# A change to a kernel

A Trainium2 kernel in raw Bass for eight cores. Each change is traced through the code before it is run; then its result is given, and at the end why.

## The inputs

From the reference program:

~~~python
D_MODEL = 1024
BATCH = 1
SEQ = 512
DEPTH = 1
MEM_LEN = 256
MEM_HEADS = 4
MEM_HEAD_DIM = D_MODEL // 8
RET_HEADS = 4
RET_QK_DIM = D_MODEL // 8
RET_V_DIM = D_MODEL // 4
RET_CHUNK = 128
ROPE_BASE = 10000.0
POOL_WINDOWS = (2, 4, 8, 16)
POOL_GROUP = D_MODEL // 8
POOL_WIDTH = POOL_GROUP * len(POOL_WINDOWS)
FFN_HIDDEN = 4 * D_MODEL
N_BRANCHES = 3
EPS = 1e-6
RET_QK_W = RET_HEADS * RET_QK_DIM
RET_V_W = RET_HEADS * RET_V_DIM
MEM_Q_W = MEM_HEADS * MEM_HEAD_DIM
COL_SIZES = (RET_QK_W, RET_QK_W, RET_V_W, RET_V_W, POOL_WIDTH, MEM_Q_W, N_BRANCHES * D_MODEL)
COL_SPLITS = tuple(int(s) for s in np.cumsum(COL_SIZES)[:-1])
IN_PROJ_W = int(sum(COL_SIZES))
kernel_name = "hybrid_retention_pool_memory_encoder"
_drawn_inputs = setup_inputs
def setup_inputs(seed: int = 0) -> dict:
    key = jax.random.key(seed)
    ks = jax.random.split(key, 20)
    f32 = jnp.float32
    def dense(k, shape, fan_in):
        return jax.random.normal(k, shape, f32) * (fan_in ** -0.5)
    base = 1.0 - 2.0 ** (-5.0 - jnp.arange(RET_HEADS, dtype=f32))
    base_logit = jnp.log(base) - jnp.log1p(-base)
    decay_logit = base_logit[None, None, :] + 0.05 * jax.random.normal(ks[3], (DEPTH, 2, RET_HEADS), f32)
    return {
        "x": jax.random.normal(ks[0], (BATCH, SEQ, D_MODEL), f32),
        "mem": jax.random.normal(ks[1], (BATCH, MEM_LEN, D_MODEL), f32),
        "w_in": dense(ks[2], (DEPTH, D_MODEL, IN_PROJ_W), D_MODEL),
        "ret_decay_logit": decay_logit,
        "w_ret_o": dense(ks[4], (DEPTH, RET_V_W, D_MODEL), RET_V_W),
        "w_pool_grp": dense(ks[5], (DEPTH, len(POOL_WINDOWS), POOL_GROUP, POOL_GROUP), POOL_GROUP),
        "pool_scale": 1.0 + 0.1 * jax.random.normal(ks[6], (DEPTH, POOL_WIDTH), f32),
        "w_pool_o": dense(ks[7], (DEPTH, POOL_WIDTH, D_MODEL), POOL_WIDTH),
        "w_mem_kv": dense(ks[8], (DEPTH, D_MODEL, 2 * MEM_Q_W), D_MODEL),
        "w_mem_o": dense(ks[9], (DEPTH, MEM_Q_W, D_MODEL), MEM_Q_W),
        "w_out": dense(ks[10], (DEPTH, D_MODEL, D_MODEL), D_MODEL),
        "w_ff1": dense(ks[11], (DEPTH, D_MODEL, FFN_HIDDEN), D_MODEL),
        "w_ff2": dense(ks[12], (DEPTH, FFN_HIDDEN, D_MODEL), FFN_HIDDEN),
        "norm1_g": 1.0 + 0.05 * jax.random.normal(ks[13], (DEPTH, D_MODEL), f32),
        "norm2_g": 1.0 + 0.05 * jax.random.normal(ks[14], (DEPTH, D_MODEL), f32),
        "mem_norm_g": 1.0 + 0.05 * jax.random.normal(ks[15], (D_MODEL,), f32),
        "final_norm_g": 1.0 + 0.05 * jax.random.normal(ks[16], (D_MODEL,), f32),
    }
def setup_inputs(seed=0):
    import zlib
    import numpy as np
    out = dict(_drawn_inputs(seed))
    spreads = {}
    factors = {'mem_norm_g': 8.0, 'pool_scale': 4.135, 'norm2_g': 3.112}
    for name, (base, spread) in spreads.items():
        noise = np.random.default_rng([zlib.crc32(name.encode()), seed]).standard_normal(out[name].shape)
        drawn = base * np.exp(spread * noise) if base else spread * noise
        out[name] = __import__('jax').numpy.asarray(drawn.astype(out[name].dtype))
    for name, factor in factors.items():
        out[name] = (out[name] * factor).astype(out[name].dtype)
    return out
~~~

## The kernel

This version passes the check below. Parts that the changes do not touch are left out, as marked.

~~~python
from contextlib import ExitStack
import numpy as np
import concourse.bass as bass
from concourse import mybir
FP32 = mybir.dt.float32
FP32R = mybir.dt.float32r
ALU = mybir.AluOpType
ACT = mybir.ActivationFunctionType
AX = mybir.AxisListType
CORES = 8
P = 128
D = 1024
S = 512
TOK = S // CORES
KD = D // P
TT = S // P
M = 256
MT = M // P
HEADS = 4
VD = 256
HALF = D // 2
POOL_WINDOWS = (2, 4, 8, 16)
HALO = max(POOL_WINDOWS) // 2
NEAR = TOK + 2 * HALO
OWN = slice(HALO, HALO + TOK)
HIDDEN = 4 * D
FF_GROUPS = HIDDEN // D
EPS = 1e-6
QK_SCALE = float(P) ** -0.5
BLOCK = 2048
RING = 10
CHUNKS = 3
KB = 1024
SBUF_BASE, SBUF_END = 16512, 229344
STAGES, BLOCKS = {}, 0
# ... lines 36 to 38 left out
    STAGES[_name] = (BLOCKS, _count)
    BLOCKS += _count
BANK_USES = ([f"xt{t}{c}" for t in range(TT) for c in range(2)] + [f"k{i}" for i in range(HEADS)]
             + ["qm", "gate_r", "qmT"] + [f"mt{t}{c}" for t in range(MT) for c in range(2)] + ["gate_p"]
             + [f"mk{i}" for i in range(HEADS)] + ["sT0", "sT1", "pool", "ms", "gate_m", "g"]
             + [f"G{q}" for q in range(4)] + ["eT", "mix", "vx", "vy", "yT"] + [f"am{q}" for q in range(4)]
             + ["o_pool", "retT", "ax", "ay", "o_ret", "attT", "o_mem0", "o_mem1", "mrgT0", "out0", "mrgT1", "out1", "x1T0",
# ... lines 46 to 48 left out
BANK_OF = {name: (n % 8, n // 8) for n, name in enumerate(BANK_USES)}
KEY_STAGES = ("k", "mk")
BY_BLOCKS = {"vx": "v", "vy": "v", "ax": "mv", "ay": "mv", "o_mem1": "o_mem", "out1": "out"}
KEY_BLOCKS = [n for stage in KEY_STAGES for n in range(STAGES[stage][0], sum(STAGES[stage]))]
def used_count(n):
    return n + 1 - sum(b <= n for b in KEY_BLOCKS)
def encoder_kernel(nc, x_rot, x_half, mem, stream, params, ident_d, cos_d, sin_d, dist_d, band_d, pair_d,
                   grp_d, gain_rows_d, sel_d, out):
    ctx = ExitStack()
    with ctx:
        top = [SBUF_BASE]
        def at(name, offset, width, dtype=FP32, parts=P):
            assert offset + 4 * width <= SBUF_END, name
            return nc.alloc_sbuf_tensor_at(name, [parts, width], dtype, offset=offset)
        def sb(name, width, dtype=FP32, parts=P):
            offset = -(-top[0] // 32) * 32
            top[0] = offset + 4 * width
            return at(name, offset, width, dtype, parts)
        def region(kb):
            here = [top[0]]
            top[0] += kb * KB
            end = top[0]
            def placed(name, width, dtype=FP32, parts=P):
                offset, here[0] = here[0], here[0] + 4 * width
                assert here[0] <= end, name
                return at(name, offset, width, dtype, parts)
            def again():
                here[0] = end - kb * KB
            return placed, again
        def sem(name):
            return ctx.enter_context(nc.semaphore(name))
        def tiles(t, width):
            return t[:, :].rearrange("p (k s) -> p k s", s=width)
        def r32(ap):
            return ap.bitcast(FP32)
        ring = [sb(f"ring{s}", BLOCK) for s in range(RING)]
        placed, again = region(16)
        x_nat = tiles(placed("x_nat", TT * D), D)
# ... lines 87 to 89 left out
        mem_hi, mem_lo = tiles(mr_hi, D), tiles(mr_lo, D)
# ... lines 91 to 93 left out
        row_hi, row_lo = tiles(hr_hi, D), tiles(hr_lo, D)
# ... lines 95 to 101 left out
        mem_nat = tiles(placed("mem_nat", MT * D), D)
# ... lines 103 to 107 left out
        GT = tiles(placed("GT", KD * 256), 256)
# ... lines 109 to 117 left out
        qm_nat = placed("qm_nat", S)
        q_swap, q_cos, q_sin = (placed(n, HEADS * TOK) for n in ("q_swap", "q_cos", "q_sin"))
        again()
        pool_nat, expo, scores = placed("pool_nat", S), placed("expo", S), placed("scores", 2 * S)
        mixT, swish, o_nat, att_nat = placed("mixT", 256), placed("swish", S), placed("o_nat", S), placed("att_nat", 256)
# ... lines 123 to 125 left out
        junk = placed("square_junk", D)
        again()
        decay = placed("decay", TT * HEADS * TOK)
# ... lines 129 to 132 left out
        ident, pair = sb("ident", P), sb("pair", P)
        par = sb("params", 3 * KD + 4 + 2 * HEADS)
        g1, g_mem, g2 = (par[:, KD * j:KD * (j + 1)] for j in range(3))
        pscale, logit = par[:, 3 * KD:3 * KD + 4], par[:, 3 * KD + 4:]
        tiny = sb
        ssq, msq, rms = tiny("ssq", 8), tiny("msq", 8), tiny("rms", 8)
        minus_half = tiny("minus_half", 8)
        lg_work, exp_abs, lg_z, lg_z2, log_g = (tiny(n, 8) for n in ("lg_work", "exp_abs", "lg_z", "lg_z2", "log_g"))
        row_max, row_sum, row_inv = tiny("row_max", 2), tiny("row_sum", 2), tiny("row_inv", 2)
        stats, moments = tiny("stats", 12), tiny("moments", 4)
# ... lines 143 to 145 left out
        bank = [ctx.enter_context(nc.psum_tensor(f"bank{b}", [P, S], FP32)) for b in range(8)]
        raw_in = [sem(f"raw_in{s}") for s in range(RING)]
        rows_in = [sem(f"rows_in{s}") for s in range(TT + MT)]
        params_in, ident_in, rope_in, dist_in = sem("params_in"), sem("ident_in"), sem("rope_in"), sem("dist_in")
# ... lines 150 to 154 left out
        scores_set, scores_rounded, rope_set = sem("scores_set"), sem("scores_rounded"), sem("rope_set")
        bank_full = [sem(f"bank_full{b}") for b in range(8)]
        bank_free = [sem(f"bank_free{b}") for b in range(8)]
        consts_set = sem("consts_set")
        squares_summed, msq_set, rms_set, normed = (sem(n) for n in ("squares_summed", "msq_set", "rms_set", "normed"))
        hT_ready, near_ready, memT_ready = sem("hT_ready"), sem("near_ready"), sem("memT_ready")
        logit_abs, logit_exp, log_decay_set, decay_set = (sem(n) for n in ("logit_abs", "logit_exp", "log_decay_set",
                                                                           "decay_set"))
        halves_swapped, sin_done, kT_ready = sem("halves_swapped"), sem("sin_done"), sem("kT_ready")
        qm_copied, q_swapped, q_sin_done, qT_ready = (sem(n) for n in ("qm_copied", "q_swapped", "q_sin_done",
                                                                       "qT_ready"))
# ... lines 166 to 168 left out
        pool_copied, mixT_ready, yT_ready = sem("pool_copied"), sem("mixT_ready"), sem("yT_ready")
        sig_set = sem("sig_set")
# ... lines 171 to 178 left out
        def psum(name):
            return bank[BANK_OF[name][0]]
        def free_sem(name):
            return bank_free[BANK_OF[name][0]]
        def full(name):
            stage = BY_BLOCKS.get(name, name)
            if stage in STAGES:
                first, count = STAGES[stage]
                return block_used, used_count(first + count - 1)
            if name[0] == "k":
                return keys_done, int(name[1]) + 1
            if name[:2] == "mk":
                return mem_keys_done, int(name[2]) + 1
            b = BANK_OF[name][0]
            counted = [u for u in BANK_USES if BANK_OF[u][0] == b and u not in STAGES and u not in BY_BLOCKS
                       and u[0] != "k" and u[:2] != "mk"]
            return bank_full[b], counted.index(name) + 1
        def by_gain(gain, k0, k1, width):
            return gain[:, k0:k1].unsqueeze(2).broadcast_to([P, k1 - k0, width])
        block = ctx.enter_context(nc.Block())
        @block.sync
        def _(sp):
            def load_blocks(stage):
                first, count = STAGES[stage]
                for n in range(first, first + count):
                    if n >= RING:
                        old = n - RING
                        if old in KEY_BLOCKS:
                            sp.wait_ge(chunks_split, 4 * (KEY_BLOCKS.index(old) + 1))
                        else:
                            sp.wait_ge(block_used, used_count(old))
                    whole = D if n == BLOCKS - 1 else BLOCK
                    sp.dma_start(ring[n % RING][:, 0:whole], stream[n][:, 0:whole]).then_inc(raw_in[n % RING], 16)
                    if whole < BLOCK:
                        sp.dma_start(ring[n % RING][:, whole:], stream[n][:, whole:]).then_inc(tail_in, 16)
            sp.dma_start(x_nat[:, 0, :], x_rot[0:P, :]).then_inc(rows_in[0], 16)
            sp.dma_start(ident[:, :], ident_d).then_inc(ident_in, 16)
            sp.dma_start(par[:, :], params).then_inc(params_in, 16)
            for t in range(1, TT):
                sp.dma_start(x_nat[:, t, :], x_rot[t * P:(t + 1) * P, :]).then_inc(rows_in[t], 16)
            load_blocks("k")
            sp.dma_start(dist[:, :], dist_d).then_inc(dist_in, 16)
            sp.dma_start(cos[0:P // 2, :], cos_d).then_inc(rope_in, 16)
            sp.dma_start(sin[P // 2:P, :], sin_d).then_inc(rope_in, 16)
            load_blocks("qm")
            for t in range(MT):
                sp.dma_start(mem_nat[:, t, :], mem[t * P:(t + 1) * P, :]).then_inc(rows_in[TT + t], 16)
            for dst, src in ((band[0:NEAR, :], band_d), (grp[:, :], grp_d), (pair[:, :], pair_d)):
                sp.dma_start(dst, src).then_inc(late_in, 16)
            for stage in list(STAGES)[2:]:
                if stage == "out":
                    sp.wait_ge(GT_ready, 4)
                    for dst, src in ((xh[:, :], x_half), (gain_rows[:, :], gain_rows_d), (sel[:, :], sel_d)):
                        sp.dma_start(dst, src).then_inc(final_in, 16)
                load_blocks(stage)
            for c in range(2):
                cols = slice(c * HALF // 2, (c + 1) * HALF // 2)
                sp.wait_ge(y_ready[c], 1)
                sp.dma_start(out[:, cols], y[:, cols]).then_inc(stored, 16)
            sp.wait_ge(stored, 32)
        LATE, FINAL = 3 * 16, 3 * 16
        def chunk_free(q):
            if q % KD == KD - 1:
                return keys_done, HEADS
            return chunk_used, q + 1 - q // KD
        @block.tensor
        def _(pe):
            def open_bank(name):
                b, uses = BANK_OF[name]
                if uses:
                    pe.wait_ge(bank_free[b], uses)
            def block_in(n):
                pe.wait_ge(raw_in[n % RING], 16 * (n // RING + 1))
                return ring[n % RING]
            def project(stage, lhs, blocks=None):
                first, count = STAGES[stage]
                dst = psum(stage)
                for b in range(count) if blocks is None else blocks:
                    if b == 0:
                        open_bank(stage)
                    w = block_in(first + b)
                    for kk in range(2):
                        k = 2 * b + kk
                        if first + b == BLOCKS - 1 and kk:
                            pe.wait_ge(tail_in, 16)
                        for half in range(2):
                            c = kk * D + half * HALF
                            last = pe.matmul(dst[half * TOK:(half + 1) * TOK, :], lhs(k), w[:, c:c + HALF],
                                             start=k == 0, stop=k == 2 * count - 1)
                    last.then_inc(block_used, 1)
# ... lines 269 to 285 left out
            def transpose_halves(name, src, first, tiles):
                open_bank(name)
                for c in range(tiles):
                    cols = slice((first + c) * P, (first + c + 1) * P)
                    last = pe.transpose(psum(name)[:, c * P:(c + 1) * P], src[:, cols], ident[:, :])
                last.then_inc(full(name)[0], 1)
            def halves_of(tile):
                return lambda j: tile[:, j * TOK:(j + 1) * TOK]
            def own(k):
                return hN[:, k, OWN]
            def three(dst, wh, wl, xh, xl, first, last):
                pe.matmul(dst, wh, xh, start=first, stop=False)
                pe.matmul(dst, wh, xl, start=False, stop=False)
                return pe.matmul(dst, wl, xh, start=False, stop=last)
            def keys(stage, x_hi, x_lo, width, done):
                for i in range(HEADS):
                    open_bank(f"{stage}{i}")
                for k in range(KD):
                    q = KEY_STAGES.index(stage) * KD + k
                    pe.wait_ge(chunks_split, q + 1)
                    for i in range(HEADS):
                        c = (q % CHUNKS) * S + i * P
                        last = three(psum(f"{stage}{i}")[:, 0:width], wk_hi[:, c:c + P], wk_lo[:, c:c + P],
                                     x_hi[:, k, :], x_lo[:, k, :], k == 0, k == KD - 1)
                        if k == KD - 1:
                            last.then_inc(done, 1)
                    if k < KD - 1:
                        last.then_inc(chunk_used, 1)
# ... lines 314 to 325 left out
                            last = pe.matmul(psum(uses[i])[half * TOK:(half + 1) * TOK, 0:width], lhs(k, head),
                                             w[:, c:c + width], start=k == 0, stop=k == KD - 1)
                    last.then_inc(block_used, 1)
            def turn_rows(kind, t, rows, s):
                pe.wait_ge(normed, s + 1)
                for c in range(2):
                    name = f"{kind}{t}{c}"
                    open_bank(name)
                    for j in range(4):
                        f = (4 * c + j) * P
                        last = pe.transpose(psum(name)[:, j * P:(j + 1) * P], rows[:, t, f:f + P], ident[:, :])
                    last.then_inc(full(name)[0], 1)
            pe.wait_ge(ident_in, 16)
            for t in range(TT):
                turn_rows("xt", t, x_nat, t)
            pe.wait_ge(hT_ready, 2 * TT)
            keys("k", hT_hi, hT_lo, S, keys_done)
            pe.wait_ge(near_ready, 1)
            project("qm", own)
            project("gate_r", own)
            pe.wait_ge(qm_copied, 1)
            transpose_halves("qmT", qm_nat, 0, 4)
            for t in range(MT):
                turn_rows("mt", t, mem_nat, TT + t)
            project("gate_p", own)
            pe.wait_ge(memT_ready, 2 * MT)
            keys("mk", memT_hi, memT_lo, M, mem_keys_done)
            pe.wait_ge(kT_ready, HEADS)
# ... lines 354 to 432 left out
            def am_head(k, head):
                c = (head % 2) * P + (head // 2) * TOK
                return amT[:, k, c:c + TOK]
# ... lines 436 to 442 left out
            def att_head(head):
                return attT[:, (head % 2) * P + (head // 2) * TOK:(head % 2) * P + (head // 2 + 1) * TOK]
            for part in range(2):
                project_part("o_mem", att_head, part)
            def turn_merged(part):
                pe.wait_ge(merged, part + 1)
                transpose_halves(f"mrgT{part}", sig["r"], 2 * part, 2)
# ... lines 450 to 467 left out
            def turn_hidden(g):
                pe.wait_ge(relu_set, g + 1)
                transpose_halves(f"hidT{g}", relu[g % 2], 0, 4)
# ... lines 471 to 483 left out
            def hidden(k):
                return halves_of(hidT[k // KD])(k % KD)
# ... lines 486 to 495 left out
            last.then_inc(full("norm_f")[0], 1)
        @block.scalar
        def _(act):
            def square_rows(s, rows):
                act.wait_ge(rows_in[s], 16)
                if s:
                    act.wait_ge(squares_summed, s)
                act.activation(junk[:, :], rows, ACT.Square, accum_out=ssq[:, s:s + 1]).then_inc(squares_summed, 1)
            def sigmoid(dst, name):
                act.wait_ge(*full(name))
                act.activation(dst[:, :], psum(name)[:, :], ACT.Sigmoid).then_inc(sig_set, 1)
            def round_turned(name, dst):
                act.wait_ge(*full(name))
                act.activation(dst, psum(name)[:, :].rearrange("p (k n) -> p k n", n=P), ACT.Copy)\
                    .then_inc(turned_rounded, 1)
            def round_x(t):
                for c in range(2):
                    round_turned(f"xt{t}{c}", hT_hi[:, 4 * c:4 * c + 4, t * P:(t + 1) * P])
            def round_chunk(q, gain):
                n, k = KEY_BLOCKS[q // 4], q % KD
                act.wait_ge(raw_in[n % RING], 16 * (n // RING + 1))
                if q >= CHUNKS:
                    act.wait_ge(*chunk_free(q - CHUNKS))
                act.activation(wk_hi[:, (q % CHUNKS) * S:(q % CHUNKS + 1) * S],
                               ring[n % RING][:, (q % 4) * S:(q % 4 + 1) * S], ACT.Copy, scale=gain[:, k:k + 1])\
                    .then_inc(chunk_rounded, 1)
            def round_rows(s, dst, src):
                act.wait_ge(normed, s + 1)
                act.activation(dst, src, ACT.Copy).then_inc(rows_rounded, 1)
            for t in range(TT):
                square_rows(t, x_nat[:, t, :])
                if t >= 2:
                    round_x(t - 2)
            round_x(2)
            act.wait_ge(params_in, 16)
            round_chunk(0, g1)
            round_x(3)
            for q in range(1, CHUNKS):
                round_chunk(q, g1)
            act.wait_ge(logit_abs, 1)
            act.activation(exp_abs[:, :], lg_work[:, :], ACT.Exp).then_inc(logit_exp, 1)
            for q in range(CHUNKS, 6):
                round_chunk(q, g1)
            half = P // 2
            act.wait_ge(rope_in, 32)
            act.activation(cos[half:P, :], cos[0:half, :], ACT.Copy).then_inc(rope_set, 1)
            act.activation(sin[0:half, :], sin[half:P, :], ACT.Copy, scale=-1.0).then_inc(rope_set, 1)
            for q in range(6, KD):
                round_chunk(q, g1)
            act.wait_ge(log_decay_set, 1)
            act.activation(decay[:, :], decay[:, :], ACT.Exp).then_inc(decay_set, 1)
            for i in range(HEADS):
                act.wait_ge(*full(f"k{i}"))
# ... lines 549 to 551 left out
                act.activation(dst[0:half, :], src[half:P, :], ACT.Copy)
                act.activation(dst[half:P, :], src[0:half, :], ACT.Copy).then_inc(halves_swapped, 1)
            act.wait_ge(keys_done, HEADS)
            act.wait_ge(near_ready, 1)
            for t in range(TT):
                round_rows(t, row_hi[:, t, :], x_nat[:, t, :])
            act.wait_ge(*full("qm"))
            act.activation(qm_nat[:, :], psum("qm")[:, :], ACT.Copy).then_inc(qm_copied, 1)
            act.wait_ge(qm_copied, 1)
            act.sem_inc(free_sem("qm"), 1)
            sigmoid(sig["r"], "gate_r")
            act.wait_ge(*full("qmT"))
            turned = psum("qmT")[:, :].rearrange("p (h c n) -> p h c n", c=2, n=TOK)
            swap = q_swap[:, :].rearrange("p (h n) -> p h n", n=TOK)
# ... lines 566 to 578 left out
            for i in range(HEADS):
                act.wait_ge(*full(f"mk{i}"))
                act.activation(mkT[:, i, :], psum(f"mk{i}")[:, 0:M], ACT.Copy).then_inc(mkT_ready, 1)
            for t in range(MT):
                round_rows(TT + t, mem_hi[:, t, :], mem_nat[:, t, :])
            for jj in range(2):
                act.wait_ge(scores_set, jj + 1)
                act.activation(sT_hi[:, jj * S:(jj + 1) * S], scores[:, jj * S:(jj + 1) * S], ACT.Copy)\
                    .then_inc(scores_rounded, 1)
            act.wait_ge(*full("pool"))
            act.activation(pool_nat[0:NEAR, :], psum("pool")[0:NEAR, :], ACT.Copy).then_inc(pool_copied, 1)
            act.wait_ge(max_set, 1)
            for i in range(2):
                act.activation(expo[:, i * M:(i + 1) * M], psum("ms")[:, i * M:(i + 1) * M], ACT.Exp,
# ... lines 593 to 596 left out
            act.wait_ge(*full("eT"))
            act.activation(aT_hi, psum("eT")[:, :], ACT.Copy).then_inc(expo_rounded, 1)
            act.wait_ge(*full("mix"))
            act.activation(mixT[:, :], psum("mix")[:, 0:4 * TOK], ACT.Copy).then_inc(mixT_ready, 1)
            act.wait_ge(*full("retT"))
            act.activation(retT[:, :], psum("retT")[:, :], ACT.Copy).then_inc(retT_ready, 1)
# ... lines 603 to 610 left out
            def square_hidden(g):
                act.wait_ge(*full(f"hidT{g}"))
                act.activation(hidT[g][:, :], psum(f"hidT{g}")[:, :], ACT.Square).then_inc(hidT_ready, 1)
# ... lines 614 to 626 left out
            act.wait_ge(x2_squared, 2)
            act.activation(y[:, HALF // 2:], x2g[:, HALF // 2:], ACT.Copy, scale=rms_f[:, 0:1]).then_inc(y_ready[1], 1)
        @block.vector
        def _(dve):
            steps = [0]
            def link(ins):
                ins.then_inc(vec_step, 1)
                steps[0] += 1
                dve.wait_ge(vec_step, steps[0])
            def mean_square(s):
                if s < TT:
                    dve.wait_ge(squares_summed, s + 1)
                dve.tensor_scalar(msq[:, s:s + 1], ssq[:, s:s + 1], 1.0 / D, EPS, ALU.mult, ALU.add)\
                    .then_inc(msq_set, 1)
            def norm_rows(s, rows):
                dve.wait_ge(rms_set, s + 1)
                dve.tensor_scalar(rows, rows, rms[:, s:s + 1], None, ALU.mult).then_inc(normed, 1)
            def gained(name, dst, gain, k0, k1, width):
                dve.wait_ge(*full(name))
                return dve.tensor_tensor(dst, psum(name)[:, 0:(k1 - k0) * width]
                                         .rearrange("p (k n) -> p k n", n=width),
                                         by_gain(gain, k0, k1, width), ALU.mult)
            def rest_of_turned(name, count, dst, hi):
                dve.wait_ge(turned_rounded, count)
                return dve.tensor_tensor(dst, psum(name)[:, :].rearrange("p (k n) -> p k n", n=P), r32(hi),
                                         ALU.subtract)
            def rest_of_x(t):
                for c in range(2):
                    name = f"xt{t}{c}"
                    tile = (slice(None), slice(4 * c, 4 * c + 4), slice(t * P, (t + 1) * P))
                    rest_of_turned(name, 2 * t + c + 1, hT_lo[tile], hT_hi[tile]).then_inc(free_sem(name), 1)
            def rest_of_chunk(q, gain):
                n, k, c = KEY_BLOCKS[q // 4], q % KD, slice((q % CHUNKS) * S, (q % CHUNKS + 1) * S)
                dve.wait_ge(chunk_rounded, q + 1)
                dve.scalar_tensor_tensor(out=wk_lo[:, c], in0=ring[n % RING][:, (q % 4) * S:(q % 4 + 1) * S],
                                         scalar=gain[:, k:k + 1], in1=r32(wk_hi[:, c]), op0=ALU.mult,
                                         op1=ALU.subtract).then_inc(chunks_split, 1)
            def rest_of_rows(s, dst, src, hi):
                dve.wait_ge(rows_rounded, s + 1)
                dve.tensor_tensor(dst, src, r32(hi), ALU.subtract).then_inc(rows_split, 1)
            dve.memset(ssq2[:, :], 0.0)
            dve.memset(ssq_f[:, :], 0.0)
            for t in range(TT):
                mean_square(t)
                norm_rows(t, x_nat[:, t, :])
                if t >= 2:
                    rest_of_x(t - 2)
            rest_of_x(2)
            dve.wait_ge(params_in, 16)
            rest_of_chunk(0, g1)
            rest_of_x(3)
            for t in range(TT):
                for c in range(2):
                    b, uses = BANK_OF[f"xt{t}{c}"]
                    dve.wait_ge(bank_free[b], uses + 1)
            dve.sem_inc(hT_ready, 2 * TT)
            for q in range(1, CHUNKS):
                rest_of_chunk(q, g1)
            link(dve.tensor_tensor(hN, r32(hT_hi[:, :, 0:NEAR]), r32(hT_lo[:, :, 0:NEAR]), ALU.add))
            dve.tensor_tensor(hN, hN, by_gain(g1, 0, KD, NEAR), ALU.mult).then_inc(near_ready, 1)
            dve.tensor_scalar(lg_work[:, :], logit, -1.0, None, ALU.mult).then_inc(vec_step, 1)
            steps[0] += 1
            dve.wait_ge(vec_step, steps[0])
# ... lines 690 to 704 left out
                rest_of_chunk(q, g1)
            dve.wait_ge(dist_in, 16)
            dve.wait_ge(squares_summed, TT)
            by_head = decay[:, :].rearrange("p (j h n) -> p j h n", h=HEADS, n=TOK)
            for i in range(HEADS):
                dve.tensor_scalar(far[:, :], dist[:, :], 0.0, log_g[:, i:i + 1], ALU.max, ALU.mult)
                link(dve.tensor_scalar(near[:, :], dist[:, :], 0.0, log_g[:, 4 + i:5 + i], ALU.min, ALU.mult))
# ... lines 712 to 716 left out
            for t in range(MT):
                s = TT + t
                dve.wait_ge(rows_in[s], 16)
                if t:
                    dve.wait_ge(msq_set, s)
                link(dve.scalar_tensor_tensor(out=mem_squares, in0=mem_nat[:, t, :], scalar=1.0, in1=mem_nat[:, t, :],
                                              op0=ALU.mult, op1=ALU.mult, accum_out=ssq[:, s:s + 1]))
                mean_square(s)
                norm_rows(s, mem_nat[:, t, :])
            dve.wait_ge(rope_set, 2)
            for i in range(HEADS):
# ... lines 728 to 732 left out
                dve.wait_ge(free_sem(name), BANK_OF[name][1] + 1)
                dve.wait_ge(sin_done, i + 1)
                dve.tensor_tensor(kT[:, i, :], k_cos[:, :], k_sin[i % 2][:, :], ALU.add).then_inc(kT_ready, 1)
            for t in range(TT):
                rest_of_rows(t, row_lo[:, t, :], x_nat[:, t, :], row_hi[:, t, :])
            dve.wait_ge(sig_set, 1)
            dve.sem_inc(free_sem("gate_r"), 1)
            dve.wait_ge(q_swapped, 1)
            turned = psum("qmT")[:, :].rearrange("p (h c n) -> p h c n", c=2, n=TOK)
            q_cos_h = q_cos[:, :].rearrange("p (h n) -> p h n", n=TOK)
            dve.tensor_tensor(q_cos_h, turned[:, :, 0, :], cos[:, OWN].unsqueeze(1).broadcast_to([P, HEADS, TOK]),
                              ALU.mult).then_inc(free_sem("qmT"), 1)
            dve.wait_ge(free_sem("qmT"), BANK_OF["qmT"][1] + 1)
            dve.wait_ge(q_sin_done, 1)
            dve.tensor_tensor(qT[:, :], q_cos[:, :], q_sin[:, :], ALU.add).then_inc(qT_ready, 1)
# ... lines 748 to 759 left out
            for t in range(MT):
                rest_of_rows(TT + t, mem_lo[:, t, :], mem_nat[:, t, :], mem_hi[:, t, :])
            dve.wait_ge(decay_set, 1)
            for jj in range(2):
                name = f"sT{jj}"
                dve.wait_ge(*full(name))
                dve.scalar_tensor_tensor(out=scores[:, jj * S:(jj + 1) * S], in0=psum(name)[:, :], scalar=QK_SCALE,
                                         in1=decay[:, jj * S:(jj + 1) * S], op0=ALU.mult, op1=ALU.mult)\
                    .then_inc(scores_set, 1)
            for jj in range(2):
                c = slice(jj * S, (jj + 1) * S)
                dve.wait_ge(scores_rounded, jj + 1)
                dve.tensor_tensor(sT_lo[:, c], scores[:, c], r32(sT_hi[:, c]), ALU.subtract).then_inc(sT_ready, 1)
            dve.wait_ge(sig_set, 2)
            dve.sem_inc(free_sem("gate_p"), 1)
            dve.wait_ge(mkT_ready, HEADS)
# ... lines 776 to 787 left out
            dve.reciprocal(row_inv[:, :], row_sum[:, :])
            def pair_of_tiles(name, dst, q, gain, ready):
                gained(name, dst[:, 2 * q:2 * q + 2, :], gain, 2 * q, 2 * q + 2, 256).then_inc(ready, 1)
                dve.wait_ge(ready, q + 1)
                dve.sem_inc(free_sem(name), 1)
            dve.wait_ge(sig_set, 3)
            dve.sem_inc(free_sem("gate_m"), 1)
            dve.wait_ge(sig_set, 4)
            dve.tensor_tensor(swish[:, :], swish[:, :], psum("g")[:, :], ALU.mult).then_inc(free_sem("g"), 1)
            dve.wait_ge(free_sem("g"), BANK_OF["g"][1] + 1)
            for q in range(4):
                pair_of_tiles(f"G{q}", GT, q, g1, GT_ready)
# ... lines 800 to 868 left out
            def relu_group(g):
                name = f"ff1_{g}"
                dve.wait_ge(*full(name))
                if g >= 2:
                    dve.wait_ge(*full(f"hidT{g - 2}"))
                dve.tensor_scalar(relu[g % 2][:, :], psum(name)[:, :], 0.0, None, ALU.max).then_inc(relu_set, 1)
                dve.wait_ge(relu_set, g + 1)
                dve.sem_inc(free_sem(name), 1)
# ... lines 877 to 903 left out
        def _(pool):
            pool.memset(minus_half[:, :], -0.5).then_inc(consts_set, 1)
            pool.wait_ge(consts_set, 1)
            def inv_sqrt(dst, src, width):
                return pool.tensor_tensor(dst, src, minus_half[:, 0:width], ALU.pow)
            for t in range(TT):
                pool.wait_ge(msq_set, t + 1)
                inv_sqrt(rms[:, t:t + 1], msq[:, t:t + 1], 1).then_inc(rms_set, 1)
            for s in range(TT, TT + MT):
                pool.wait_ge(msq_set, s + 1)
                inv_sqrt(rms[:, s:s + 1], msq[:, s:s + 1], 1).then_inc(rms_set, 1)
            pool.wait_ge(rope_set, 2)
            for i in range(HEADS):
                pool.wait_ge(halves_swapped, i + 1)
                if i >= 2:
                    pool.wait_ge(kT_ready, i - 1)
                pool.tensor_tensor(k_sin[i % 2][:, :], swapped[i % 2][:, :], sin[:, :], ALU.mult).then_inc(sin_done, 1)
            pool.wait_ge(q_swapped, 1)
            pool.tensor_tensor(q_sin[:, :].rearrange("p (h n) -> p h n", n=TOK),
                               q_swap[:, :].rearrange("p (h n) -> p h n", n=TOK),
                               sin[:, OWN].unsqueeze(1).broadcast_to([P, HEADS, TOK]), ALU.mult)\
                .then_inc(q_sin_done, 1)
            pool.wait_ge(var_set, 1)
            inv_sqrt(ret_rstd[:, :], ret_var[:, :], 2).then_inc(rstd_set, 1)
            pool.wait_ge(ms_f_set, 1)
            inv_sqrt(rms_f[:, :], ms_f[:, :], 2).then_inc(rms_f_set, 1)
def rotated_rows(core):
    return (np.arange(S) + core * TOK - HALO) % S
# ... lines 932 to 934 left out
    own = core * TOK + np.arange(TOK)
# ... lines 936 to 956 left out
def blocks_of(w):
    k, cols = w.shape[0] // P, w.shape[1]
    per = BLOCK // cols
    return w.reshape(k // per, per, P, cols).transpose(0, 2, 1, 3).reshape(k // per, P, BLOCK)
def by_halves(w):
    return w.reshape(-1, 2, KD // 2, P, w.shape[1]).transpose(0, 2, 1, 3, 4).reshape(w.shape)
def weight_stream(w_in, w_ret_o, w_pool_o, w_mem_kv, w_mem_o, w_out, w_ff1, w_ff2):
    w = w_in[0]
    q, k, v, g = w[:, 0:512], w[:, 512:1024], w[:, 1024:2048], w[:, 2048:3072]
    pool, mq, gates = w[:, 3072:3584], w[:, 3584:4096], w[:, 4096:]
    parts = {"k": k, "qm": np.concatenate([q, mq], axis=1), "gate_r": gates[:, 0:D], "gate_p": gates[:, D:2 * D],
             "gate_m": gates[:, 2 * D:], "mk": w_mem_kv[0][:, 0:512], "mv": w_mem_kv[0][:, 512:], "pool": pool,
             "g": g, "v": v, "o_pool": w_pool_o[0], "o_mem": w_mem_o[0], "o_ret": by_halves(w_ret_o[0]),
             "out": by_halves(w_out[0]), "ff2": by_halves(w_ff2[0])}
    for j in range(FF_GROUPS):
        parts[f"ff1_{j}"] = by_halves(w_ff1[0][:, j * D:(j + 1) * D])
    return np.ascontiguousarray(np.concatenate([blocks_of(parts[s]) for s in STAGES]))
def kernel(x, mem, w_in, ret_decay_logit, w_ret_o, w_pool_grp, pool_scale, w_pool_o, w_mem_kv, w_mem_o, w_out,
           w_ff1, w_ff2, norm1_g, norm2_g, mem_norm_g, final_norm_g):
    from concourse.bass_utils import run_bass_kernel_spmd
    def by_tile(gain):
        return gain.reshape(-1, P).T
    g2 = norm2_g[0].reshape(2, KD // 2, P).transpose(2, 1, 0).reshape(P, KD)
    params = np.ascontiguousarray(np.concatenate(
        [by_tile(norm1_g[0]), by_tile(mem_norm_g), g2, by_tile(pool_scale[0]),
         np.broadcast_to(ret_decay_logit[0].reshape(1, 2 * HEADS), (P, 2 * HEADS))], axis=1))
# ... lines 983 to 991 left out
        own = x[0, core * TOK:(core + 1) * TOK]
# ... lines 993 to 997 left out
    ap = {name: nc.dram_tensor(f"in_{name}", a.shape, FP32, kind="ExternalInput").ap()
          for name, a in in_maps[0].items()}
    out = nc.dram_tensor("out", (P, HALF), FP32, kind="ExternalOutput").ap()
# ... lines 1001 to 1005 left out
    rows = [result.results[c]["out"].reshape(2, TOK, HALF).transpose(1, 0, 2).reshape(TOK, D) for c in range(CORES)]
    return np.concatenate(rows)[None]
~~~

## The check

Each version is built for the chip and then run in the instruction-level simulator with its race detector on. The run must end, and the outputs must be finite and agree with the reference within bounds. A version can fail by a data race, a semaphore race, a deadlock, NaN or inf, wrong values, a read of memory that it has not written, or a refusal by the build. The simulator fills memory that was never written with NaN and refuses most reads of bytes that still belong to an earlier tile.

## Change 1, to the kernel above

~~~diff
--- before.py
+++ after.py
@@ -39,7 +39,7 @@
     STAGES[_name] = (BLOCKS, _count)
     BLOCKS += _count
 BANK_USES = ([f"xt{t}{c}" for t in range(TT) for c in range(2)] + [f"k{i}" for i in range(HEADS)]
-             + ["qm", "gate_r", "qmT"] + [f"mt{t}{c}" for t in range(MT) for c in range(2)] + ["gate_p"]
+             + ["own", "qm", "gate_r", "qmT"] + [f"mt{t}{c}" for t in range(MT) for c in range(2)] + ["gate_p"]
              + [f"mk{i}" for i in range(HEADS)] + ["sT0", "sT1", "pool", "ms", "gate_m", "g"]
              + [f"G{q}" for q in range(4)] + ["eT", "mix", "vx", "vy", "yT"] + [f"am{q}" for q in range(4)]
              + ["o_pool", "retT", "ax", "ay", "o_ret", "attT", "o_mem0", "o_mem1", "mrgT0", "out0", "mrgT1", "out1", "x1T0",
@@ -136,6 +136,7 @@
         pscale, logit = par[:, 3 * KD:3 * KD + 4], par[:, 3 * KD + 4:]
         tiny = sb
         ssq, msq, rms = tiny("ssq", 8), tiny("msq", 8), tiny("rms", 8)
+        score_div, score_scale, own_rms = tiny("score_div", TT), tiny("score_scale", TT), tiny("own_rms", 2)
         minus_half = tiny("minus_half", 8)
         lg_work, exp_abs, lg_z, lg_z2, log_g = (tiny(n, 8) for n in ("lg_work", "exp_abs", "lg_z", "lg_z2", "log_g"))
         row_max, row_sum, row_inv = tiny("row_max", 2), tiny("row_sum", 2), tiny("row_inv", 2)
@@ -157,6 +158,7 @@
         bank_free = [sem(f"bank_free{b}") for b in range(8)]
         consts_set = sem("consts_set")
         squares_summed, msq_set, rms_set, normed = (sem(n) for n in ("squares_summed", "msq_set", "rms_set", "normed"))
+        score_scale_set, own_set = sem("score_scale_set"), sem("own_set")
         hT_ready, near_ready, memT_ready = sem("hT_ready"), sem("near_ready"), sem("memT_ready")
         logit_abs, logit_exp, log_decay_set, decay_set = (sem(n) for n in ("logit_abs", "logit_exp", "log_decay_set",
                                                                            "decay_set"))
@@ -211,10 +213,7 @@
                     sp.dma_start(ring[n % RING][:, 0:whole], stream[n][:, 0:whole]).then_inc(raw_in[n % RING], 16)
                     if whole < BLOCK:
                         sp.dma_start(ring[n % RING][:, whole:], stream[n][:, whole:]).then_inc(tail_in, 16)
-            sp.dma_start(x_nat[:, 0, :], x_rot[0:P, :]).then_inc(rows_in[0], 16)
-            sp.dma_start(ident[:, :], ident_d).then_inc(ident_in, 16)
-            sp.dma_start(par[:, :], params).then_inc(params_in, 16)
-            for t in range(1, TT):
+            for t in range(TT):
                 sp.dma_start(x_nat[:, t, :], x_rot[t * P:(t + 1) * P, :]).then_inc(rows_in[t], 16)
             load_blocks("k")
             sp.dma_start(dist[:, :], dist_d).then_inc(dist_in, 16)
@@ -326,8 +325,8 @@
                             last = pe.matmul(psum(uses[i])[half * TOK:(half + 1) * TOK, 0:width], lhs(k, head),
                                              w[:, c:c + width], start=k == 0, stop=k == KD - 1)
                     last.then_inc(block_used, 1)
-            def turn_rows(kind, t, rows, s):
-                pe.wait_ge(normed, s + 1)
+            def turn_rows(kind, t, rows, rows_sem, count):
+                pe.wait_ge(rows_sem, count)
                 for c in range(2):
                     name = f"{kind}{t}{c}"
                     open_bank(name)
@@ -337,16 +336,22 @@
                     last.then_inc(full(name)[0], 1)
             pe.wait_ge(ident_in, 16)
             for t in range(TT):
-                turn_rows("xt", t, x_nat, t)
+                turn_rows("xt", t, x_nat, rows_in[t], 16)
             pe.wait_ge(hT_ready, 2 * TT)
             keys("k", hT_hi, hT_lo, S, keys_done)
+            pe.wait_ge(rms_set, 1)
+            open_bank("own")
+            for half in range(2):
+                last = pe.matmul(psum("own")[half * TOK:(half + 1) * TOK, 0:2], ident[:, OWN], rms[:, 0:2],
+                                 start=True, stop=True)
+            last.then_inc(full("own")[0], 1)
             pe.wait_ge(near_ready, 1)
             project("qm", own)
             project("gate_r", own)
             pe.wait_ge(qm_copied, 1)
             transpose_halves("qmT", qm_nat, 0, 4)
             for t in range(MT):
-                turn_rows("mt", t, mem_nat, TT + t)
+                turn_rows("mt", t, mem_nat, normed, t + 1)
             project("gate_p", own)
             pe.wait_ge(memT_ready, 2 * MT)
             keys("mk", memT_hi, memT_lo, M, mem_keys_done)
@@ -496,6 +501,10 @@
             last.then_inc(full("norm_f")[0], 1)
         @block.scalar
         def _(act):
+            act.dma_start(ident[:, :], ident_d).then_inc(ident_in, 16)
+            act.dma_start(par[:, :], params).then_inc(params_in, 16)
+            act.wait_ge(consts_set, 1)
+            act.activation(junk[:, 0:8], minus_half[:, :], ACT.Square)
             def square_rows(s, rows):
                 act.wait_ge(rows_in[s], 16)
                 if s:
@@ -503,7 +512,7 @@
                 act.activation(junk[:, :], rows, ACT.Square, accum_out=ssq[:, s:s + 1]).then_inc(squares_summed, 1)
             def sigmoid(dst, name):
                 act.wait_ge(*full(name))
-                act.activation(dst[:, :], psum(name)[:, :], ACT.Sigmoid).then_inc(sig_set, 1)
+                act.activation(dst[:, :], psum(name)[:, :], ACT.Sigmoid, scale=own_rms[:, 0:1]).then_inc(sig_set, 1)
             def round_turned(name, dst):
                 act.wait_ge(*full(name))
                 act.activation(dst, psum(name)[:, :].rearrange("p (k n) -> p k n", n=P), ACT.Copy)\
@@ -519,23 +528,19 @@
                 act.activation(wk_hi[:, (q % CHUNKS) * S:(q % CHUNKS + 1) * S],
                                ring[n % RING][:, (q % 4) * S:(q % 4 + 1) * S], ACT.Copy, scale=gain[:, k:k + 1])\
                     .then_inc(chunk_rounded, 1)
-            def round_rows(s, dst, src):
-                act.wait_ge(normed, s + 1)
+            def round_rows(dst, src):
                 act.activation(dst, src, ACT.Copy).then_inc(rows_rounded, 1)
             for t in range(TT):
-                square_rows(t, x_nat[:, t, :])
-                if t >= 2:
-                    round_x(t - 2)
-            round_x(2)
+                round_x(t)
             act.wait_ge(params_in, 16)
-            round_chunk(0, g1)
-            round_x(3)
-            for q in range(1, CHUNKS):
+            for q in range(CHUNKS):
                 round_chunk(q, g1)
+            square_rows(0, x_nat[:, 0, :])
             act.wait_ge(logit_abs, 1)
             act.activation(exp_abs[:, :], lg_work[:, :], ACT.Exp).then_inc(logit_exp, 1)
             for q in range(CHUNKS, 6):
                 round_chunk(q, g1)
+                square_rows(q - CHUNKS + 1, x_nat[:, q - CHUNKS + 1, :])
             half = P // 2
             act.wait_ge(rope_in, 32)
             act.activation(cos[half:P, :], cos[0:half, :], ACT.Copy).then_inc(rope_set, 1)
@@ -554,9 +559,10 @@
             act.wait_ge(keys_done, HEADS)
             act.wait_ge(near_ready, 1)
             for t in range(TT):
-                round_rows(t, row_hi[:, t, :], x_nat[:, t, :])
+                round_rows(row_hi[:, t, :], x_nat[:, t, :])
             act.wait_ge(*full("qm"))
-            act.activation(qm_nat[:, :], psum("qm")[:, :], ACT.Copy).then_inc(qm_copied, 1)
+            act.wait_ge(own_set, 1)
+            act.activation(qm_nat[:, :], psum("qm")[:, :], ACT.Copy, scale=own_rms[:, 0:1]).then_inc(qm_copied, 1)
             act.wait_ge(qm_copied, 1)
             act.sem_inc(free_sem("qm"), 1)
             sigmoid(sig["r"], "gate_r")
@@ -580,13 +586,15 @@
                 act.wait_ge(*full(f"mk{i}"))
                 act.activation(mkT[:, i, :], psum(f"mk{i}")[:, 0:M], ACT.Copy).then_inc(mkT_ready, 1)
             for t in range(MT):
-                round_rows(TT + t, mem_hi[:, t, :], mem_nat[:, t, :])
+                act.wait_ge(normed, t + 1)
+                round_rows(mem_hi[:, t, :], mem_nat[:, t, :])
             for jj in range(2):
-                act.wait_ge(scores_set, jj + 1)
+                act.wait_ge(scores_set, 2 * (jj + 1))
                 act.activation(sT_hi[:, jj * S:(jj + 1) * S], scores[:, jj * S:(jj + 1) * S], ACT.Copy)\
                     .then_inc(scores_rounded, 1)
             act.wait_ge(*full("pool"))
-            act.activation(pool_nat[0:NEAR, :], psum("pool")[0:NEAR, :], ACT.Copy).then_inc(pool_copied, 1)
+            act.activation(pool_nat[0:NEAR, :], psum("pool")[0:NEAR, :], ACT.Copy, scale=rms[0:NEAR, 0:1])\
+                .then_inc(pool_copied, 1)
             act.wait_ge(max_set, 1)
             for i in range(2):
                 act.activation(expo[:, i * M:(i + 1) * M], psum("ms")[:, i * M:(i + 1) * M], ACT.Exp,
@@ -634,12 +642,10 @@
                 steps[0] += 1
                 dve.wait_ge(vec_step, steps[0])
             def mean_square(s):
-                if s < TT:
-                    dve.wait_ge(squares_summed, s + 1)
                 dve.tensor_scalar(msq[:, s:s + 1], ssq[:, s:s + 1], 1.0 / D, EPS, ALU.mult, ALU.add)\
                     .then_inc(msq_set, 1)
             def norm_rows(s, rows):
-                dve.wait_ge(rms_set, s + 1)
+                dve.wait_ge(rms_set, s - TT + 2)
                 dve.tensor_scalar(rows, rows, rms[:, s:s + 1], None, ALU.mult).then_inc(normed, 1)
             def gained(name, dst, gain, k0, k1, width):
                 dve.wait_ge(*full(name))
@@ -666,22 +672,19 @@
                 dve.tensor_tensor(dst, src, r32(hi), ALU.subtract).then_inc(rows_split, 1)
             dve.memset(ssq2[:, :], 0.0)
             dve.memset(ssq_f[:, :], 0.0)
+            dve.memset(rms[:, :], 0.0).then_inc(consts_set, 1)
             for t in range(TT):
-                mean_square(t)
-                norm_rows(t, x_nat[:, t, :])
-                if t >= 2:
-                    rest_of_x(t - 2)
-            rest_of_x(2)
-            dve.wait_ge(params_in, 16)
-            rest_of_chunk(0, g1)
-            rest_of_x(3)
+                rest_of_x(t)
             for t in range(TT):
                 for c in range(2):
                     b, uses = BANK_OF[f"xt{t}{c}"]
                     dve.wait_ge(bank_free[b], uses + 1)
             dve.sem_inc(hT_ready, 2 * TT)
-            for q in range(1, CHUNKS):
+            dve.wait_ge(params_in, 16)
+            for q in range(CHUNKS):
                 rest_of_chunk(q, g1)
+            dve.wait_ge(squares_summed, 1)
+            mean_square(0)
             link(dve.tensor_tensor(hN, r32(hT_hi[:, :, 0:NEAR]), r32(hT_lo[:, :, 0:NEAR]), ALU.add))
             dve.tensor_tensor(hN, hN, by_gain(g1, 0, KD, NEAR), ALU.mult).then_inc(near_ready, 1)
             dve.tensor_scalar(lg_work[:, :], logit, -1.0, None, ALU.mult).then_inc(vec_step, 1)
@@ -705,6 +708,9 @@
                 rest_of_chunk(q, g1)
             dve.wait_ge(dist_in, 16)
             dve.wait_ge(squares_summed, TT)
+            link(dve.tensor_scalar(score_div[:, :], ssq[:, 0:TT], 1.0 / (D * QK_SCALE), EPS / QK_SCALE,
+                                   ALU.mult, ALU.add))
+            dve.reciprocal(score_scale[:, :], score_div[:, :]).then_inc(score_scale_set, 1)
             by_head = decay[:, :].rearrange("p (j h n) -> p j h n", h=HEADS, n=TOK)
             for i in range(HEADS):
                 dve.tensor_scalar(far[:, :], dist[:, :], 0.0, log_g[:, i:i + 1], ALU.max, ALU.mult)
@@ -718,7 +724,7 @@
                 s = TT + t
                 dve.wait_ge(rows_in[s], 16)
                 if t:
-                    dve.wait_ge(msq_set, s)
+                    dve.wait_ge(msq_set, t + 1)
                 link(dve.scalar_tensor_tensor(out=mem_squares, in0=mem_nat[:, t, :], scalar=1.0, in1=mem_nat[:, t, :],
                                               op0=ALU.mult, op1=ALU.mult, accum_out=ssq[:, s:s + 1]))
                 mean_square(s)
@@ -733,6 +739,10 @@
                 dve.wait_ge(free_sem(name), BANK_OF[name][1] + 1)
                 dve.wait_ge(sin_done, i + 1)
                 dve.tensor_tensor(kT[:, i, :], k_cos[:, :], k_sin[i % 2][:, :], ALU.add).then_inc(kT_ready, 1)
+            dve.wait_ge(*full("own"))
+            dve.tensor_scalar(own_rms[:, :], psum("own")[:, 0:2], 1.0, None, ALU.mult).then_inc(own_set, 1)
+            dve.wait_ge(own_set, 1)
+            dve.sem_inc(free_sem("own"), 1)
             for t in range(TT):
                 rest_of_rows(t, row_lo[:, t, :], x_nat[:, t, :], row_hi[:, t, :])
             dve.wait_ge(sig_set, 1)
@@ -760,12 +770,15 @@
             for t in range(MT):
                 rest_of_rows(TT + t, mem_lo[:, t, :], mem_nat[:, t, :], mem_hi[:, t, :])
             dve.wait_ge(decay_set, 1)
+            dve.wait_ge(score_scale_set, 1)
             for jj in range(2):
                 name = f"sT{jj}"
                 dve.wait_ge(*full(name))
-                dve.scalar_tensor_tensor(out=scores[:, jj * S:(jj + 1) * S], in0=psum(name)[:, :], scalar=QK_SCALE,
-                                         in1=decay[:, jj * S:(jj + 1) * S], op0=ALU.mult, op1=ALU.mult)\
-                    .then_inc(scores_set, 1)
+                for j in (2 * jj, 2 * jj + 1):
+                    here, there = slice((j % 2) * 256, (j % 2 + 1) * 256), slice(j * 256, (j + 1) * 256)
+                    dve.scalar_tensor_tensor(out=scores[:, there], in0=psum(name)[:, here],
+                                             scalar=score_scale[:, j:j + 1], in1=decay[:, there],
+                                             op0=ALU.mult, op1=ALU.mult).then_inc(scores_set, 1)
             for jj in range(2):
                 c = slice(jj * S, (jj + 1) * S)
                 dve.wait_ge(scores_rounded, jj + 1)
@@ -793,7 +806,8 @@
             dve.wait_ge(sig_set, 3)
             dve.sem_inc(free_sem("gate_m"), 1)
             dve.wait_ge(sig_set, 4)
-            dve.tensor_tensor(swish[:, :], swish[:, :], psum("g")[:, :], ALU.mult).then_inc(free_sem("g"), 1)
+            dve.scalar_tensor_tensor(out=swish[:, :], in0=psum("g")[:, :], scalar=own_rms[:, 0:1], in1=swish[:, :],
+                                     op0=ALU.mult, op1=ALU.mult).then_inc(free_sem("g"), 1)
             dve.wait_ge(free_sem("g"), BANK_OF["g"][1] + 1)
             for q in range(4):
                 pair_of_tiles(f"G{q}", GT, q, g1, GT_ready)
@@ -906,11 +920,9 @@
             pool.wait_ge(consts_set, 1)
             def inv_sqrt(dst, src, width):
                 return pool.tensor_tensor(dst, src, minus_half[:, 0:width], ALU.pow)
-            for t in range(TT):
-                pool.wait_ge(msq_set, t + 1)
-                inv_sqrt(rms[:, t:t + 1], msq[:, t:t + 1], 1).then_inc(rms_set, 1)
-            for s in range(TT, TT + MT):
-                pool.wait_ge(msq_set, s + 1)
+            pool.wait_ge(consts_set, 2)
+            for n, s in enumerate((0, TT, TT + 1)):
+                pool.wait_ge(msq_set, n + 1)
                 inv_sqrt(rms[:, s:s + 1], msq[:, s:s + 1], 1).then_inc(rms_set, 1)
             pool.wait_ge(rope_set, 2)
             for i in range(HEADS):
~~~

### Trace

1. The diff, in order.
- `BANK_USES` gains `"own"` after the four `k` entries, which shifts every later bank.
- New `score_div`, `score_scale` and `own_rms` tiles, and semaphores `score_scale_set` and `own_set`.
- SP loses the `ident` and `par` loads; they move to ACT.
- PE: `turn_rows` takes a semaphore and count. `xt` waits `rows_in[t]`, `mt` waits `normed`. A new `own` matmul picks rows of `rms`.
- ACT: `consts_set` wait and a Square of `minus_half` into `junk`; sigmoid, `qm` and `pool` copies gain scales; squares move between chunks; row rounding loses `normed`; `scores_set` counts double.
- DVE: `rms` memset increments `consts_set`; x normalisation is removed; `score_scale`, the `own_rms` copy, split score multiplies and a scaled `swish` are added.
- Pool: waits `consts_set` 2 and computes columns 0, 4 and 5.

2. Bank shift. Indices 0 to 7 are `xt00..xt31`, 8 to 11 are `k0..k3`, and `own` is 12: bank 4, uses 1. `open_bank("own")` waits `bank_free[4] >= 1`, which `rest_of_x(2)` supplies for `xt20`. `qm` becomes index 13, bank 5, and waits for `xt21` to be freed. `own` is freed by DVE's `sem_inc`. In `full("own")` the name starts with neither `k` nor `mk`, so it is entry 1 of the counted list for bank 4 and the count is 2. The PE opens `own` between `k` and `qm`, matching the list. Later orders are partly left out, but one inserted entry preserves their sequence.

3. Loads on ACT. `ident_in` and `params_in` each still have one DMA and a full count of 16, and the PE, ACT and DVE waits remain. The Trainium skill's DMA page allows plain DMAs from ACT. This closes.

4. `xt` path. `x_nat` is no longer overwritten by normalisation; PE waits `rows_in[t] >= 16` before transposing. ACT `round_x(t)` waits the bank's full count, DVE `rest_of_x(t)` waits `turned_rounded` 2t+1 and 2t+2, up to 8 for t=3. DVE then waits all eight banks free before `hT_ready` rises by 8. Nothing is lost.

5. Could moving the squares deadlock? ACT rounds chunks 0, 1 and 2 with no chunk wait, then `square_rows(0)`. DVE splits those three, waits `squares_summed` 1, and runs `mean_square(0)`, `hN` and the logit work. ACT then waits `logit_abs`. For q = 3, 4, 5 the squares are s = 1, 2, 3, each waiting the previous count. PE consumes chunks once `hT_ready` is up. No cycle appears.

6. `rms_set` and `msq_set` counts. Pool waits `msq_set` 1, 2, 3 for columns 0, 4, 5. `norm_rows(4)` waits 4-4+2 = 2, and `norm_rows(5)` waits 3. DVE's `if t` wait is `msq_set >= 2`, which is the increment for row tile 4. `normed` is now 1 and 2, matching `turn_rows("mt", ...)` and the ACT waits. All agree.

7. `own` matmul. `ident[:, OWN]` is 128 by 64, columns 8 to 71; `rms[:, 0:2]` is 128 by 2. The output is `rms` rows 8 to 71, repeated in both partition halves. Column 1 is zero from DVE's memset. Is that memset ordered before PE? Pool waits `consts_set >= 2`, which needs both increments, then writes column 0 and raises `rms_set`, which PE waits. This pair closes.

8. Consumers of `own_rms`. DVE reads PSUM after `full("own")` and raises `own_set`; ACT waits it before `qm` and its later sigmoids. DVE itself waits `own_set` before later use. ACT does the `k` half swaps before waiting, so DVE's preceding `kT` loop is not blocked.

9. Arithmetic of the scores. k and the retained rows are both unnormalised, so each key needs rms squared times `QK_SCALE`. `score_div` is (ssq/D + EPS)/`QK_SCALE`, and its reciprocal is exactly that. For jj=1, j=2 reads PSUM columns 0 to 255 and writes 512 to 767; j=3 reads 256 to 511 and writes 768 to 1023. The counts 2 and 4 match ACT. `link` orders `score_div` before `reciprocal`, and `score_scale_set` orders the rest. q, the gates and `g` receive `own_rms`; `pool` receives `rms[0:80, 0:1]`, the same rows its output holds. The values agree.

10. `consts_set`. Before the change it had one increment, by Pool's `pool.memset(minus_half[:, :], -0.5).then_inc(consts_set, 1)`. Now DVE's `dve.memset(rms[:, :], 0.0).then_inc(consts_set, 1)` also raises it. Nothing orders these two: both engines run them at their start with no wait ahead. Two waits use the value 1: ACT's `act.wait_ge(consts_set, 1)` and Pool's `pool.wait_ge(consts_set, 1)`.

11. Can ACT's wait be met by the wrong increment? If DVE's third memset completes first, the count is 1 while `minus_half` may not be written. ACT then executes `act.activation(junk[:, 0:8], minus_half[:, :], ACT.Square)`, whose data is Pool's. No other wait stands between Pool's memset and this read. ACT's preceding instructions are two DMA issues, which give no order with Pool. The architecture page of the Trainium skill says engines run in parallel and synchronise only through semaphores. So either increment can satisfy a wait meant for Pool's.

12. Does Pool's second wait rescue it? Pool's `wait_ge(consts_set, 2)` needs both increments and protects Pool's own use of `minus_half` and `rms`. It does nothing for ACT, and Pool's own wait for 1 is ambiguous in the same way. In a simulated run Pool's single small memset may well finish before DVE's third one, so the bytes read may be right; `junk` is only scratch there. The ambiguity does not depend on that timing.

13. Remaining: `junk` is written first in 8 columns and then by squares on the same ACT queue, its later contents unused by the printed lines. `swish` with `psum("g")` has one PSUM tensor input, which is legal. SBUF growth is under 100 bytes.

14. Weighing. The value chain, counts and banks hold. The one fault is that `consts_set` reaches 1 by either of two unordered increments while ACT and Pool wait for 1. This is present on every schedule as a wait that different increments can meet; the unordered read of `minus_half` is its consequence and could be reported as a data race instead. The forecast is a semaphore race on `consts_set`.

Verdict before the run: it fails with a semaphore race (chance of passing: 6 in 100).

### Result

The version failed with a semaphore race.

~~~text
SemaphoreRace: DVE (I-1518) increments semaphore 152:consts_set from 1 to 2 and is not ordered after Pool (I-1899)'s wait for it >= 1, which can be met by Pool (I-1898) (incremented it to 1) and also by this update: on hardware the wait may pass after either.
~~~

## Trying a fix

Step 10 found this fault: I-1518 is DVE's memset of `rms`, I-1898 Pool's memset of `minus_half`, I-1899 Pool's wait for 1 on `consts_set`. A repair must order DVE's increment after Pool's; one DVE wait serves both waits for 1.

~~~diff
--- before.py
+++ after.py
@@ -673,4 +673,5 @@
             dve.memset(ssq2[:, :], 0.0)
             dve.memset(ssq_f[:, :], 0.0)
+            dve.wait_ge(consts_set, 1)
             dve.memset(rms[:, :], 0.0).then_inc(consts_set, 1)
             for t in range(TT):
~~~

DVE's increment now follows Pool's, the one that the waits for 1 count, so it is safe even if it lands before those waits pass. Pool's memset waits for nothing, so no cycle forms, and Pool's wait for 2 still covers `rms`. No semaphore or space is added. The main risk is a hidden second fault: the new Square writes `junk[:, 0:8]` with no semaphore before `square_rows(0)` overwrites it on ACT. Left-out lines add some doubt; passing remains likelier. Chance of passing: 76 in 100.

The patched version failed with a data race.

~~~text
RaceCondition: Single-core race (core 0)
WRITE(square_junk_105) without proper synchronization with prior op WRITE(square_junk_105) which is Activation instruction #3, but this WRITE is only synchronized with Activation instructions through #0.
Prior Instruction I-1333 : ACT Activation out=[dt.float32@square_junk_105_set:[[1024, 128], [1, 8]]] in=[dt.float32@minus_half_125_set:[[8, 128], [1, 8]], 0, 1, 0] func=ActivationFunctionType.Square 
Current Instruction I-1358 : ACT Activation out=[dt.float32@square_junk_105_set:[[1024, 128], [1, 1024]], dt.float32@ssq_119_set:[[8, 128], [1, 1]]] in=[dt.float32@x_nat_53_set:[[4096, 128], [1, 1024]], 0, 1, 0] func=ActivationFunctionType.Square  update:S[squares_summed]++1
~~~

### A second try, on top of the first

The first fault is gone: `consts_set` is no longer named, and a fault it hid now shows. I-1333, the Square of `minus_half` that change 1 added, writes 8 columns of `junk`; I-1358, a Square of 1024 columns of `x_nat`, overwrites them. It is likely `square_rows(0)`, because later calls wait `squares_summed`, while `if s:` skips that wait for 0. I-1333 increments nothing, so no wait can order it, and queue order alone is not accepted; the message has ACT synchronized only through #0, before #3. Step 13 relied on that queue order. The repair here counts I-1333's completion and waits for it before the first full write. A semaphore of its own leaves every other count alone, takes no SBUF, and orders later users of `junk`'s bytes through `squares_summed`.

~~~diff
--- before.py
+++ after.py
@@ -159,5 +159,5 @@
         consts_set = sem("consts_set")
         squares_summed, msq_set, rms_set, normed = (sem(n) for n in ("squares_summed", "msq_set", "rms_set", "normed"))
-        score_scale_set, own_set = sem("score_scale_set"), sem("own_set")
+        score_scale_set, own_set, first_square = sem("score_scale_set"), sem("own_set"), sem("first_square")
         hT_ready, near_ready, memT_ready = sem("hT_ready"), sem("near_ready"), sem("memT_ready")
         logit_abs, logit_exp, log_decay_set, decay_set = (sem(n) for n in ("logit_abs", "logit_exp", "log_decay_set",
@@ -505,5 +505,5 @@
             act.dma_start(par[:, :], params).then_inc(params_in, 16)
             act.wait_ge(consts_set, 1)
-            act.activation(junk[:, 0:8], minus_half[:, :], ACT.Square)
+            act.activation(junk[:, 0:8], minus_half[:, :], ACT.Square).then_inc(first_square, 1)
             def square_rows(s, rows):
                 act.wait_ge(rows_in[s], 16)
@@ -536,4 +536,5 @@
             for q in range(CHUNKS):
                 round_chunk(q, g1)
+            act.wait_ge(first_square, 1)
             square_rows(0, x_nat[:, 0, :])
             act.wait_ge(logit_abs, 1)
~~~

The first Square now raises `first_square`, and ACT waits for that 1 before `square_rows(0)` rewrites `junk`; later squares follow through `squares_summed`. The producer precedes the wait on the same engine and needs only `consts_set`, so no deadlock arises. One more semaphore must fit within the 256 on the core, of which some are reserved, and `consts_set` has number 152, so room is likely. A third fault may hide in the moved waits or the left-out lines, which keeps the forecast short of certain. Chance of passing: 82 in 100.

The patched version passed the check.

The run confirms that the two waits together pass the check; the first wait alone did not pass, the second was not tested alone, and the patched version was not run on a chip. This cures both faults, giving up the overlap of the `rms` memset with Pool's memset. "A repair must order DVE's increment" is too strong: its own semaphore would do. "So no wait can order it" is false: waiting `turned_rounded` 8, raised later on ACT, would cover it.

## Why change 1 failed

The rule, from the checker's source: an increment that a wait did not count is safe if it is ordered after that wait, or after the increments the wait counted. Before the change Pool's memset made the only increment of `consts_set`, so its wait for 1 had one meaning. The later `pool.wait_ge(consts_set, 2)` orders nothing for the earlier waits. ACT's added wait for 1 had the same fault, though the message does not name it.

The second run gives another rule: off the PE, a rewrite of bytes needs a wait or an explicit drain that covers the earlier write, even on one engine. Before the change the call for tile 0 was the first writer of `junk`, and `if s:` guarded the others.

By the code, only the checker objects (not run on a chip). Pool passes the wait for 2 before it uses `minus_half` or `rms`, and ACT's early Square, which could read `minus_half` unset, leaves only scratch in `junk`.

The trace in hindsight. Step 10 decided the first result: two unordered increments on `consts_set` against two waits for 1. Step 12 includes Pool's own wait, the pair in the message, although step 11 opens with ACT's. The result settles the doubt in step 14 about which report comes first: the semaphore race, not the `minus_half` read. Step 13 closes two ACT writes to `junk` by their shared queue; the second run reported them as a data race, and the patched version puts a wait between them. So "The one fault" in step 14 is false: this pair is a second. Recounted: `own` is index 12, bank 4, full count 2; `msq_set` runs 1, 2, 3; three 32-byte slots add 96 bytes. Steps 8, 9 and 13 rest partly on left-out lines.

To carry over. When a change adds an increment to a semaphore that already has waits, check every lower-valued wait on it: for increments of the same size that nothing else orders, as here, unless the new increment is ordered after that wait or after the increments it counted, or has its own semaphore, either update can meet it, even if a later wait asks for the full count. And when a change adds a write ahead of the first writer of a scratch tile, look for a wait between the two that covers the earlier write, on one engine too.
